# A change to a kernel

A Trainium2 kernel in Tile for eight cores. Each change is traced through the code before it is run; then its result is given, and at the end why.

## The inputs

From the reference program:

~~~python
D_MODEL = 2048
BATCH = 1
SEQ = 256
DEPTH = 1
N_HEADS = 8
HEAD_DIM = 128
N_KV_HEADS = 2
ATTN_WIDTH = N_HEADS * HEAD_DIM
KV_WIDTH = N_KV_HEADS * HEAD_DIM
IDX_HEADS = 16
IDX_DIM = 64
TOPK_MAX = 256
Q_BLOCK = 128
N_BUCKETS = 32
MAX_DISTANCE = 128
POOL_WINDOWS = (2, 4, 8, 16)
N_POOL_GROUPS = 4
POOL_WIDTH = 1024
POOL_GROUP = POOL_WIDTH // N_POOL_GROUPS
PEER_HEADS = 8
PEER_KEYS = 128
PEER_QDIM = 256
PEER_TOPK = 16
N_EXPERTS = PEER_KEYS * PEER_KEYS
PEER_CHUNK = 128
EPS = 1e-6
NEG = -1e30
SPLITS = (ATTN_WIDTH, KV_WIDTH, KV_WIDTH, IDX_HEADS * IDX_DIM, IDX_DIM, IDX_HEADS, POOL_WIDTH, D_MODEL, D_MODEL)
IN_WIDTH = sum(SPLITS)
kernel_name = 'hybrid_dsa_pool_peer_block'
_drawn_inputs = setup_float32
def setup_float32(seed: int = 0) -> dict:
    key = jax.random.key(0)
    ks = jax.random.split(key, 20)
    f32 = jnp.float32
    nrm = lambda k, shape, s: jax.random.normal(k, shape, f32) * s
    return {
        'x': nrm(ks[0], (BATCH, SEQ, D_MODEL), 1.0),
        'c': nrm(ks[1], (BATCH, D_MODEL), 1.0),
        'w_ada': nrm(ks[2], (DEPTH, D_MODEL, 6 * D_MODEL), 0.5 * D_MODEL ** -0.5),
        'b_ada': nrm(ks[3], (DEPTH, 6 * D_MODEL), 0.01),
        'g_norm1': 1.0 + nrm(ks[4], (DEPTH, D_MODEL), 0.05),
        'g_norm2': 1.0 + nrm(ks[5], (DEPTH, D_MODEL), 0.05),
        'w_in': nrm(ks[6], (DEPTH, D_MODEL, IN_WIDTH), D_MODEL ** -0.5),
        'g_q': 1.0 + nrm(ks[7], (DEPTH, HEAD_DIM), 0.05),
        'g_k': 1.0 + nrm(ks[8], (DEPTH, HEAD_DIM), 0.05),
        'rel_bias': nrm(ks[9], (N_BUCKETS, N_HEADS), 0.5),
        'pool_w': nrm(ks[10], (DEPTH, N_POOL_GROUPS, POOL_GROUP, POOL_GROUP), POOL_GROUP ** -0.5),
        'pool_scale': 1.0 + nrm(ks[11], (DEPTH, POOL_WIDTH), 0.05),
        'w_attn_br': nrm(ks[12], (DEPTH, ATTN_WIDTH, D_MODEL), ATTN_WIDTH ** -0.5),
        'w_pool_br': nrm(ks[13], (DEPTH, POOL_WIDTH, D_MODEL), POOL_WIDTH ** -0.5),
        'w_out': nrm(ks[14], (DEPTH, D_MODEL, D_MODEL), D_MODEL ** -0.5),
        'w_peer_q': nrm(ks[15], (DEPTH, D_MODEL, PEER_HEADS * PEER_QDIM), D_MODEL ** -0.5),
        'peer_keys': nrm(ks[16], (DEPTH, PEER_HEADS, 2, PEER_KEYS, PEER_QDIM // 2), (PEER_QDIM // 2) ** -0.5),
        'peer_u': nrm(ks[17], (DEPTH, N_EXPERTS, D_MODEL), D_MODEL ** -0.5),
        'peer_v': nrm(ks[18], (DEPTH, N_EXPERTS, D_MODEL), PEER_HEADS ** -0.5),
    }
def setup_float32(seed=0):
    import zlib
    import numpy as np
    out = dict(_drawn_inputs(seed))
    spreads = {}
    factors = {'b_ada': 5.24,
     'g_norm1': 4.403,
     'g_norm2': 15.885,
     'g_q': 8.0,
     'g_k': 8.0,
     'rel_bias': 3.022,
     'pool_scale': 6.214}
    for name, (base, spread) in spreads.items():
        noise = np.random.default_rng([zlib.crc32(name.encode()), seed]).standard_normal(out[name].shape)
        drawn = base * np.exp(spread * noise) if base else spread * noise
        out[name] = __import__('jax').numpy.asarray(drawn.astype(out[name].dtype))
    for name, factor in factors.items():
        out[name] = (out[name] * factor).astype(out[name].dtype)
    return out
def setup_inputs():
    return {k: jnp.asarray(v).astype(jnp.bfloat16) for k, v in setup_float32(0).items()}
~~~

## The kernel

This version passes the check below. Parts that the changes do not touch are left out, as marked.

~~~python
import math
import ml_dtypes
import numpy as np
import concourse.bass as bass
from concourse import mybir
F32 = mybir.dt.float32
BF16 = mybir.dt.bfloat16
U32 = mybir.dt.uint32
ALU = mybir.AluOpType
ACTF = mybir.ActivationFunctionType
AX = mybir.AxisListType
GROUPS = [list(range(8))]
EPS = 1e-6
ZP = 272
DEPTH = 4
def input_shard_spec():
    c = ("core_a", "core_b", "hbm")
    return {
        "w_attn_br": (None, None, c),
        "w_pool_br": (None, None, c),
        "w_out": (None, None, c),
        "w_peer_q": (None, None, c),
# ... lines 23 to 29 left out
def _bucket(dist):
    n = np.maximum(dist, 0)
    nf = np.maximum(n, 1).astype(np.float32)
    large = 16 + (np.log(nf / np.float32(16)) / math.log(8) * 16).astype(np.int32)
    return np.where(n < 16, n, np.minimum(large, 31))
def _tables():
    k = np.arange(512)
    onehot = (_bucket(255 - k)[None, :] == np.arange(32)[:, None]).astype(ml_dtypes.bfloat16)
    q, s = np.arange(256)[:, None], np.arange(256)[None, :]
    causal = np.where(s <= q, 0.0, -1e30).astype(np.float32)
    band = np.zeros((8, 256, 256), np.float32)
    for r in range(8):
        w = (2, 4, 8, 16)[r // 2]
        for t in range(256):
            st = max(t + 1 - w, 0)
            band[r, st : t + 1, t] = np.float32(1.0) / np.float32(t + 1 - st)
            band[r, t, t] -= 1.0
    eye = np.eye(128, dtype=np.float32)
    sel = np.zeros((128, 2, 96), np.float32)
    for r in range(8):
        for t in range(2):
            sel[r * 16 + np.arange(16), t, 32 + t * 16 + np.arange(16)] = 1.0
    pair = np.eye(16, dtype=np.float32).reshape(16, 8, 2).transpose(1, 0, 2).copy()
    return onehot, causal, band, np.concatenate([eye, eye[::-1]], 1), pair, sel.reshape(128, 192)
def kernel(tc, ins, outs):
    nc = tc.nc
    out = outs[0]
    onehot_np, causal_np, band_np, eye_np, pair_np, sel_np = _tables()
    onehot_d = nc.inline_tensor(onehot_np, name="tb_onehot")
    causal_d = nc.inline_tensor(causal_np, name="tb_causal")
# ... lines 60 to 63 left out
    toep_d = nc.dram_tensor("toep_scratch", [1, 512], BF16)
    pid = nc.sync.partition_id()
    vpid = nc.vector.partition_id()
    apid = nc.scalar.partition_id()
    from contextlib import ExitStack, nullcontext
    with ExitStack() as es:
        P = es.enter_context(tc.tile_pool(name="persist", bufs=1))
        W = es.enter_context(tc.tile_pool(name="work", bufs=2))
        PS = es.enter_context(tc.tile_pool(name="ps", bufs=3, space=bass.MemoryType.PSUM))
        FI = es.enter_context(tc.tile_pool(name="fi", bufs=2, space=bass.MemoryType.PSUM))
        TU = es.enter_context(tc.tile_pool(name="tu", bufs=2, space=bass.MemoryType.PSUM))
        TR = es.enter_context(tc.tile_pool(name="tr", bufs=1, space=bass.MemoryType.PSUM))
        def mmt():
            return PS.tile([128, 512], F32, name="mm", tag="mm")
        def fit():
            return FI.tile([128, 512], F32, name="fi", tag="fi")
        def p(name, shape, dt=F32):
            return P.tile(shape, dt, name=name)
        def f256(name, shape=(128, 256)):
            return W.tile(list(shape), F32, name=name, tag="f256", bufs=7)
        def g256(name, shape=(128, 256)):
            return W.tile(list(shape), F32, name=name, tag="g256", bufs=3)
        R = es.enter_context(tc.tile_pool(name="overlay", bufs=1))
        sizes = {F32: 4, BF16: 2, U32: 4}
        mid = [92672]
        def ov(off, name, shape, dt=F32, bufs=1):
            return R.tile(shape, dt, name=name, offset=off, bufs=bufs)
        def md(name, shape, dt=F32):
            n = int(np.prod(shape[1:])) * sizes[dt]
            t = ov(mid[0], name, shape, dt)
            mid[0] += -(-n // 32) * 32
            assert mid[0] <= 119296, mid[0]
            return t
        def after(d, op):
            tc.add_manual_dep(
                d.ins, op.ins.name,
                mybir.DependencyInfo(mybir.DependencyClass.Sync, mybir.DependencyReason.DATA),
                reason="behind an exchange",
            )
        bulkq = []
        def bulk(out, in_):
            with tc.issue_after(bulkq[-1].ins) if bulkq else nullcontext():
                d = nc.sync.dma_start(out=out, in_=in_)
            if len(bulkq) >= DEPTH:
                tc.add_manual_dep(
                    d.ins, bulkq[-DEPTH].ins.name,
                    mybir.DependencyInfo(mybir.DependencyClass.Sync, mybir.DependencyReason.DATA),
                    reason="bounded load queue",
                )
            bulkq.append(d)
        def bulk_j(dst, src, n=4):
            m = dst.shape[1] // n
            for i in range(n):
                bulk(dst[:, i * m : i * m + m, :], src[:, i * m : i * m + m, :])
        m1_all = p("m1_all", [128, 8, 4])
        EB = 143872
# ... lines 120 to 129 left out
        ) as cc:
            sems = iter(cc.sems)
            def bcast(dst, src, **kw):
                s = next(sems)
                n0 = len(nc.cur_bb.bb.instructions)
                inc = cc.remote_dma_broadcast_einops(dst, src, remote_sem=s, **kw)
                trig = nc.cur_bb.bb.instructions[-1]
                assert len(nc.cur_bb.bb.instructions) > n0
                cc.wait_inc(s, inc, acquire=[dst])
                return trig
# ... lines 140 to 155 left out
            ioti = W.tile([128, 128], mybir.dt.int32, name="ioti", tag="sw")
# ... lines 157 to 160 left out
            def load_ada(m, t):
                bulk_j(t, wada[:, :, bass.ds(pid * 256 + 2048 * m, 256)])
                return t
            def ada_buf(i):
                return ov(76288 + 8192 * (i % 2), f"ada{i}", [128, 16, 256], BF16)
            oh = p("oh", [32, 512], BF16)
            nc.gpsimd.dma_start(out=oh[:], in_=onehot_d[:, :])
            relb = p("relb", [32, 1], BF16)
            with nc.allow_non_contiguous_dma(reason="one column"):
                nc.gpsimd.dma_start(out=relb[:], in_=ins["rel_bias"][:, :])
            prow = p("prow", [128, 128], BF16)
            nc.vector.memset(prow[:], 0.0)
            bada = ins["b_ada"][0].rearrange("(m c) -> m c", m=6)
            for h in range(2):
                nc.sync.dma_start(out=prow[h * 6 : h * 6 + 6, :], in_=bada[:, bass.ds(pid * 256 + 128 * h, 128)])
            nc.gpsimd.dma_start(out=prow[12:28, :], in_=ins["g_norm1"][0].rearrange("(j p) -> j p", p=128))
            nc.gpsimd.dma_start(out=prow[30:31, :], in_=ins["pool_scale"][:, :])
            nc.gpsimd.dma_start(out=prow[31:32, :], in_=ins["g_q"][:, :])
            nc.gpsimd.dma_start(out=prow[32:33, :], in_=ins["g_k"][:, :])
            nc.sync.dma_start(
                out=prow[28:30, :], in_=ins["g_norm2"][0].rearrange("(j p) -> j p", p=128)[bass.ds(pid * 2, 2), :]
            )
            adas = {0: load_ada(0, ada_buf(0)), 1: load_ada(1, ada_buf(1))}
            win = ins["w_in"][0].rearrange("(j p) c -> p j c", p=128)
            wi = ov(16384, "wi", [128, 16, 208], BF16)
            bulk(wi[:, :, 128:208], win[:, :, 2560:2640])
            bulk_j(wi[:, :, 0:128], win[:, :, bass.ds(pid * 128 + 1536, 128)])
            n_m1 = len(bulkq) - 2
            pair = p("pair", [128, 2])
            nc.sync.dma_start(out=pair[64:80, :], in_=pair_d[bass.ds(pid, 1), :, :].rearrange("o p c -> (o p) c"))
            wq = ov(23040, "wq", [128, 16, 256], BF16)
            wv = ov(31232, "wv", [128, 16, 256], BF16)
            bulk_j(wq[:, :, 128:256], win[:, :, bass.ds((pid // 4) * 128 + 1024, 128)])
            bulk_j(wv[:, :, 0:128], win[:, :, bass.ds((pid // 4) * 128 + 1280, 128)])
            bulk_j(wq[:, :, 0:128], win[:, :, bass.ds(pid * 128, 128)])
            bulk_j(wv[:, :, 128:256], win[:, :, bass.ds(pid * 128 + 2640, 128)])
            with tc.issue_after(bulkq[-1].ins):
                pw = p("pw", [128, 2, 128], BF16)
                nc.sync.dma_start(out=pw[:], in_=ins["pool_w"][0, 0].rearrange("(t p) e -> p t e", p=128))
                x_own = md("x_own", [128, 2, 256], BF16)
                nc.sync.dma_start(
                    out=x_own[:], in_=ins["x"][0].rearrange("(t p) d -> p t d", p=128)[:, :, bass.ds(pid * 256, 256)]
                )
                cau = p("cau", [64, 128])
                for hf in range(2):
                    for t in range(2):
                        nc.sync.dma_start(
                            out=cau[hf * 32 + t * 16 : hf * 32 + t * 16 + 16, :],
                            in_=causal_d[bass.ds(pid * 16 + 128 * t, 16), hf * 128 : hf * 128 + 128],
                        )
                sel = p("sel", [128, 2, 96])
                nc.sync.dma_start(out=sel[:], in_=sel_d[:, :].rearrange("p (t q) -> p t q", t=2))
                band = md("band", [128, 2, 256])
                nc.sync.dma_start(out=band[:], in_=band_d[bass.ds(pid, 1), :, :].rearrange("o (t p) c -> p (o t) c", p=128))
            uview = ins["peer_u"][0].rearrange("(b p) d -> p b d", p=128)
            uns = {}
            def load_u(b):
                uns[b] = W.tile([128, 2048], BF16, name="un", tag="un", bufs=4)
                for i in range(2):
                    bulk(uns[b][:, i * 1024 : i * 1024 + 1024], uview[:, b, i * 1024 : i * 1024 + 1024])
            wg = ov(43520, "wg", [128, 16, 512], BF16)
            bulk_j(wg[:, :, 0:256], win[:, :, bass.ds(pid * 256 + 3664, 256)])
            bulk_j(wg[:, :, 256:512], win[:, :, bass.ds(pid * 256 + 5712, 256)])
            wab = ov(119296, "wab", [128, 8, 256], BF16)
            wpb = ov(123392, "wpb", [128, 8, 256], BF16)
# ... lines 226 to 229 left out
            bulk_j(wo, ins["w_out"][0].rearrange("(k p) c -> p k c", p=128))
            n_mk = len(bulkq) - 4
            adas[2] = load_ada(2, ada_buf(2))
            adas[4] = load_ada(4, ov(16384, "ada4", [128, 16, 256], BF16))
            adas[3] = load_ada(3, ov(24576, "ada3", [128, 16, 256], BF16))
            bulk_j(wpq, ins["w_peer_q"][0].rearrange("(k p) c -> p k c", p=128))
            kn = p("kn", [128, 2, 128], BF16)
            bulk(kn, ins["peer_keys"][0, 0].rearrange("t n d -> n t d"))
            for b in range(3):
                load_u(b)
            n_z = len(bulkq) - 6
            cf = p("cf", [128, 16])
            cf_act = nc.scalar.activation(cf[:], c_sb[:], ACTF.Silu)
            warm = p("warm", [128, 1])
            with tc.issue_after(cf_act.ins):
                nc.scalar.activation(warm[:], ones[:, 0:1], ACTF.Sqrt)
            cs = p("cs", [128, 16, 2], BF16)
# ... lines 247 to 250 left out
            def ada_part(ms, ps):
                for m in ms:
                    for h in range(2):
                        o = (h * 6 + m) * 2
                        for j in range(16):
                            lastmm[0] = nc.tensor.matmul(
                                ps[:, o : o + 2], adas[m][:, j, h * 128 : h * 128 + 128], cs[:, j, :],
                                start=(j == 0), stop=(j == 15),
                            )
                lo, n = min(ms), len(ms)
                psv = ps[:, 0:24].rearrange("p (h m u) -> p h m u", h=2, m=6)[:, :, lo : lo + n, :]
                dst = mod[:].rearrange("p (h m) -> p h m", h=2)[:, :, lo : lo + n]
                bb = pt[:, 0:12].rearrange("p (h m) -> p h m", h=2)[:, :, lo : lo + n]
                tmp = W.tile([128, 2, n], F32, name="adat", tag="adat")
                nc.vector.tensor_tensor(tmp[:], bb, psv[:, :, :, 0], ALU.add)
                nc.vector.tensor_add(dst, tmp[:], psv[:, :, :, 1])
            junk = ov(59904, "junk", [128, 2048], BF16)
            ssx = p("ssx", [128, 3])
            junk2 = ov(64000, "junk2", [128, 2048], BF16)
            nc.scalar.activation(junk[:], x_nat[:, 0, :], ACTF.Square, accum_out=ssx[:, 0:1])
            nc.vector.tensor_tensor_reduce(
                junk2[:, 0:1024], x_nat[:, 1, 0:1024], x_nat[:, 1, 0:1024], 1.0, 0.0, ALU.mult, ALU.add,
                accum_out=ssx[:, 1:2],
            )
            nc.scalar.activation(junk2[:, 1024:2048], x_nat[:, 1, 1024:2048], ACTF.Square, accum_out=ssx[:, 2:3])
            nc.vector.tensor_add(ssx[:, 1:2], ssx[:, 1:2], ssx[:, 2:3])
            rst = p("rst", [128, 2])
            nc.vector.tensor_scalar(rst[:], ssx[:, 0:2], 1.0 / 2048, EPS, ALU.mult, ALU.add)
            nc.scalar.activation(rst[:], rst[:], ACTF.Sqrt)
            nc.vector.reciprocal(rst[:], rst[:])
            rbp = mmt()
            for t in range(2):
                dg = W.tile([128, 128], F32, name="dg", tag="dg")
                dg_op = nc.vector.tensor_scalar_mul(dg[:], ident, rst[:, t : t + 1])
                rb_last = nc.tensor.matmul(rbp[:, t * 128 : t * 128 + 128], ones[:], dg[:], start=True, stop=True)
            rb = p("rb", [128, 256])
            rb_act = nc.scalar.copy(rb[:], rbp[:, 0:256])
            pt_ps = TR.tile([128, 128], BF16, name="trp", tag="tr")
            with tc.issue_after(rb_last.ins):
                nc.tensor.transpose(pt_ps[:], prow[:], identb[:])
            pt = p("pt", [128, 33])
            with tc.issue_after(dg_op.ins):
                nc.vector.tensor_copy(pt[:], pt_ps[:, 0:33])
            ps = fit()
            with tc.issue_after(rb_last.ins):
                nc.tensor.matmul(ps[0:1, 0:512], relb[:], oh[:], start=True, stop=True)
            trow = W.tile([1, 512], BF16, name="trow", tag="eq", bufs=1)
            with tc.issue_after(rb_act.ins):
                nc.scalar.copy(trow[:], ps[0:1, 0:512])
            nc.gpsimd.dma_start(out=toep_d[:, :], in_=trow[:])
            def keep_warm(anchor, n):
                ps = fit()
                with tc.issue_after(anchor.ins):
                    for i in range(n):
                        nc.tensor.matmul(ps[:], identb[:], iot8[:, 0:64, :], start=True, stop=True)
            ada_ps = mmt()
            ada_part([0], ada_ps)
# ... lines 308 to 321 left out
            for h in range(2):
                am = W.tile([128, 1], F32, name="am", tag="am")
                am_op = nc.vector.tensor_tensor(am[:], a1ps[h][:, 0:1], pt[:, h * 6 + 1 : h * 6 + 2], ALU.add)
                m1_copy = nc.vector.tensor_tensor(m1[:, 2 * h + 1 : 2 * h + 2], a1ps[h][:, 1:2], am[:], ALU.add)
            after(bulkq[n_m1], am_op)
            m1_trig = bcast(m1_all[:], m1[:], repeat="R p f -> S p R f")
            bias = md("bias", [128, 2, 256], BF16)
# ... lines 329 to 335 left out
            for j0 in range(0, 16, 4):
                tp = TU.tile([128, 4, 256], BF16, name="trx", tag="tu")
# ... lines 338 to 381 left out
            iw_ps = TR.tile([128, 2, 2], F32, name="iwp", tag="tr")
# ... lines 383 to 402 left out
            def emit_u(b, anchor, split=True, act_after=None):
                ut_b = ov(4096 * b, f"uT{b}", [128, 16, 128], BF16)
                for half in range(2):
                    tp = TU.tile([128, 8, 128], BF16, name="tru", tag="tu")
                    with tc.issue_after(anchor.ins):
                        for k in range(8):
                            kk = half * 8 + k
                            last = nc.tensor.transpose(tp[:, k, :], uns[b][:, kk * 128 : kk * 128 + 128], identb[:])
                    dst = ut_b[:, half * 8 : half * 8 + 8, :]
                    if half and split:
                        nc.vector.tensor_copy(dst, tp[:])
                    else:
                        with tc.issue_after(act_after.ins) if act_after else nullcontext():
                            nc.scalar.copy(dst, tp[:])
                uT[b] = ut_b
                return last
            uT = {}
            def colmajor(wt, c0, srcs):
                ps = fit()
                n = len(srcs) * 16
                i = 0
                for j in range(16):
                    for src in srcs:
                        lastmm[0] = nc.tensor.matmul(
                            ps[:, 0:256], wt[:, j, c0 : c0 + 128], src[:, j, :], start=(i == 0), stop=(i == n - 1)
                        )
                        i += 1
                return ps
# ... lines 431 to 457 left out
            for j in range(16):
                kv_last = nc.tensor.matmul(
                    vps[:, 0:64], wv[:, j, 0:128], hq[:, 0, j, :], start=(j == 0), stop=(j == 15)
                )
            v_snd = md("v_snd", [128, 64], BF16)
            nc.scalar.copy(v_snd[:], vps[:, 0:64])
            bcast(v_all[:], v_snd[:], repeat="R p t -> S p R t")
            raw, rn = head_norm(kps, 64, 1, "k", fit())
            k_snd = md("k_snd", [128, 64])
            nc.gpsimd.tensor_tensor(k_snd[:], raw[:], rn[:, 0:64], ALU.mult)
            k_trig = bcast(k_all[:], k_snd[:], repeat="R p t -> S p R t")
            scm = md("scm", [64, 128])
            sc_ps = mmt()
            def select_matmuls(anchor):
                for i in range(4):
                    hf, t = i // 2, i % 2
                    with tc.issue_after(anchor.ins):
                        last = nc.tensor.matmul(
                            sc_ps[0:64, 0:128], sel[:, t, 32 - 32 * hf : 96 - 32 * hf],
                            sc_all[:, t, hf * 128 : hf * 128 + 128], start=(i == 0), stop=(i == 3),
                        )
                return last
            q_ps = fit()
            q_half = None
            for i in range(32):
                src, j = (hh, hl)[i % 2], i // 2
                with tc.issue_after((q_half or kv_last).ins) if i in (0, 16) else nullcontext():
                    q_last = nc.tensor.matmul(
                        q_ps[:, 0:256], wq[:, j, 0:128], src[:, j, :], start=(i == 0), stop=(i == 31)
                    )
                if i == 15:
                    q_half = q_last
                    sel_last = select_matmuls(q_half)
                    q_half = sel_last
            plf = md("plf", [128, 2, 128])
            plf_ps = []
            def pool_part(t):
                ps = fit()
                for j in range(16):
                    last = nc.tensor.matmul(
                        ps[:, 0:128], hh[:, j, t * 128 : t * 128 + 128], wv[:, j, 128:256],
                        start=(j == 0), stop=(j == 15),
                    )
                plf_ps.append(ps)
                return last
            with tc.issue_after(q_last.ins):
                p0_last = pool_part(0)
            kT_ = md("kfull", [128, 4, 64])
            vT_ = md("vfull", [128, 4, 64], BF16)
            kT_copy = nc.scalar.copy(kT_[:], k_all[:, bass.ds(apid // 4 * 4, 4), :])
            with tc.issue_after(kT_copy.ins):
              vT_copy = nc.scalar.copy(vT_[:], v_all[:, bass.ds(apid // 4 * 4, 4), :])
            qraw, qrn = head_norm(q_ps, 256, 0, "q", mmt(), p0_last, vT_copy)
            q_norm = norm_mm[0].ins
            with tc.issue_after(k_trig):
                nc.gpsimd.tensor_tensor(qraw[:], qraw[:], qrn[:], ALU.mult)
            with tc.issue_after(rn_act[0].ins):
                nc.scalar.activation(warm[:], epsc[:], ACTF.Exp)
            xo = md("xo", [128, 2, 256])
            tpx = TU.tile([128, 2, 256], BF16, name="trxo", tag="tu")
            with tc.issue_after(kv_last.ins):
                for h in range(2):
                    for t in range(2):
                        nc.tensor.transpose(
                            tpx[:, h, t * 128 : t * 128 + 128], x_own[:, t, h * 128 : h * 128 + 128], identb[:]
                        )
            nc.scalar.copy(xo[:], tpx[:])
            nc.vector.tensor_tensor(scm[:], sc_ps[0:64, 0:128], cau[:], ALU.add)
            cur = scm
            m8 = p("m8", [64, 8, 8])
            for i in range(8):
                nc.vector.max(m8[:, i, :], cur[:])
                if i < 7:
                    nxt = W.tile([64, 128], F32, name="scw", tag="f256", bufs=7)
# ... lines 532 to 560 left out
            def gate(i, anchor, act_after=None):
                with tc.issue_after(anchor.ins):
                    ps = colmajor(wg, i * 128, (hh,))
                gate_last.append(lastmm[0])
                with tc.issue_after(act_after.ins) if act_after else nullcontext():
                    gate_act[0] = nc.scalar.activation(sg[:, i, :], ps[:, 0:256], ACTF.Tanh, scale=0.5)
            v_sb = md("v_sb", [128, 2, 128], BF16)
            tpv = TR.tile([128, 2, 128], BF16, name="trv", tag="tr")
# ... lines 569 to 582 left out
            for t in range(2):
                ps = lps[t]
                lg = f256("lg")
                mx = W.tile([128, 1], F32, name="mx", tag="mx")
# ... lines 587 to 593 left out
                sm = W.tile([128, 1], F32, name="sm", tag="sm")
# ... lines 595 to 599 left out
            for t in range(2):
                pe, sm = pes[t]
                nc.vector.reciprocal(sm[:], sm[:])
                pb = W.tile([128, 256], BF16, name="pb", tag="pb")
                nc.vector.tensor_scalar_mul(pb[:], pe[:], sm[:])
                tp = TR.tile([128, 2, 128], BF16, name="trp2", tag="tr")
# ... lines 606 to 644 left out
        ) as cc:
# ... lines 646 to 680 left out
            def wo_part(h, dh):
                for k in range(8):
                    last = nc.tensor.matmul(
                        wps[h][:, 0:256], wo[:, k * 2 + dh, h * 128 : h * 128 + 128], mg_all[:, dh, k, :],
                        start=(dh + k == 0), stop=(dh * 8 + k == 15),
                    )
                return last
# ... lines 688 to 692 left out
            with tc.issue_after(mg_add.ins):
                nc.vector.memset(zh[:, :, 256:ZP], 0.0)
                nc.vector.tensor_copy(zh[:, :, 256], modv[:, :, 3])
            wo_last = lastmm[0]
            for h in range(2):
                with tc.issue_after(wo_last.ins):
                    wo_last = wo_part(h, 1)
                ps = wps[h]
                nc.vector.scalar_tensor_tensor(
                    x1[:, h, :], ps[:, 0:256], gth[:, h : h + 1], xo[:, h, :], ALU.mult, ALU.add
                )
                nc.scalar.activation(zh[:, h, 0:256], x1[:, h, :], ACTF.Copy, scale=a2[:, h : h + 1])
                bcast(zh_all[:, h], zh[:, h, :], repeat="R p t -> S p R t")
                sq = f256("sq2")
                sq_act = nc.scalar.activation(sq[:], x1[:, h, :], ACTF.Square)
                sqs.append(sq)
            ss_ps = mmt()
            for h in range(2):
                nc.tensor.matmul(ss_ps[0:1, 0:256], ones[:, 0:1], sqs[h][:], start=(h == 0), stop=(h == 1))
            ss_snd = ov(EB + 9728, "ss_snd", [1, 256])
            after(bulkq[n_z], sq_act)
            nc.vector.tensor_copy(ss_snd[:], ss_ps[0:1, 0:256])
            bcast(ss_all[:], ss_snd[:], repeat="R p t -> S (R p) t")
            pqT = ov(EB + 3072, "pqT", [128, 2, 256])
            with tc.issue_after(sq_act.ins):
                nc.scalar.activation(warm[:], epsc[:], ACTF.Abs_reciprocal_sqrt)
            kT = p("kT", [128, 2, 128])
            tpk = TU.tile([128, 2, 128], BF16, name="trk", tag="tu")
            with tc.issue_after(wo_last.ins):
                for i in range(2):
                    nc.tensor.transpose(tpk[:, i, :], kn[:, i, :], identb[:])
            with tc.issue_after(sq_act.ins):
                nc.scalar.copy(kT[:], tpk[:])
            pps = [mmt(), mmt()]
            def pq_part(h, i):
                for r in range(8):
                    last = nc.tensor.matmul(
                        pps[i][:, 0:257], wpq[:, r * 2 + h, i * 128 : i * 128 + 128], zh_all[:, h, r, 0:257],
                        start=(h + r == 0), stop=(h * 8 + r == 15),
                    )
                return last
            pq_part(0, 0)
            pq_part(0, 1)
            pq_last = pq_part(1, 0)
            r2_ps = fit()
            r2_mm = nc.tensor.matmul(r2_ps[:, 0:256], ones[0:8, :], ss_all[:], start=True, stop=True)
            r2 = ov(EB + 8704, "r2", [128, 256])
            nc.scalar.activation(r2[:], r2_ps[:, 0:256], ACTF.Abs_reciprocal_sqrt, bias=epsc[:], scale=1.0 / 2048)
            with tc.issue_after(r2_mm.ins):
                pq_last = pq_part(1, 1)
            for i in range(2):
                ps = pps[i]
                nc.vector.tensor_tensor(pqT[:, i, :], ps[:, 0:256], r2[:], ALU.mult)
                bc = W.tile([128, 1], F32, name="bc", tag="bc")
                nc.vector.tensor_copy(bc[:], ps[:, 256:257])
                nc.vector.tensor_scalar_add(pqT[:, i, :], pqT[:, i, :], bc[:])
            ls_snd = ov(EB + 7168, "ls_snd", [16, 3, 256], BF16)
            for t in range(2):
                ps = mmt()
# ... lines 752 to 756 left out
                sb = f256("sub", [128, 2, 128])
                nc.scalar.copy(sb[:], ps[:, 0:256].rearrange("p (i n) -> p i n", i=2))
                v16 = W.tile([128, 2, 16], F32, name="v16", tag="v16")
                i16 = W.tile([128, 2, 16], U32, name="i16", tag="i16")
# ... lines 761 to 763 left out
                for i in range(2):
                    s2 = W.tile([128, 128], F32, name="sw", tag="sw")
# ... lines 766 to 779 left out
                b16 = W.tile([128, 16], F32, name="b16", tag="b16")
                p16 = W.tile([128, 16], U32, name="p16", tag="p16")
# ... lines 782 to 787 left out
                ab = W.tile([128, 2, 16], U32, name="ab", tag="ab")
                nc.vector.tensor_scalar(ab[:, 0, :], p16[:], 4, None, ALU.logical_shift_right)
                nc.vector.tensor_scalar(ab[:, 1, :], p16[:], 15, None, ALU.bitwise_and)
                abf = W.tile([128, 2, 16], F32, name="abf", tag="abf")
                nc.vector.tensor_copy(abf[:], ab[:])
                i16f = W.tile([128, 2, 16], F32, name="i16f", tag="i16f")
                nc.vector.tensor_copy(i16f[:], i16[:])
                lst = W.tile([128, 3, 16], BF16, name="lst", tag="lst")
                eq = W.tile([128, 2, 16, 16], F32, name="eq", tag="eq", bufs=1)
# ... lines 797 to 799 left out
                nc.vector.tensor_tensor(
                    eq[:], eq[:], i16f[:].unsqueeze(2).to_broadcast([128, 2, 16, 16]), ALU.mult
                )
                with nc.allow_low_precision(reason="whole numbers below 128"):
                    nc.vector.reduce_sum(lst[:, 0:2, :], eq[:], axis=AX.X)
                nb = W.tile([128, 1], F32, name="nb", tag="nb")
                nc.vector.tensor_scalar_mul(nb[:], b16[:, 0:1], -1.0)
                ge = W.tile([128, 16], F32, name="ge", tag="ge")
                gs = W.tile([128, 1], F32, name="gs", tag="gs")
# ... lines 809 to 811 left out
                tp = TR.tile([16, 3, 128], BF16, name="trl", tag="tr")
                for i in range(3):
                    nc.tensor.transpose(tp[:, i, :], lst[:, i, :], identb[:])
                nc.vector.tensor_copy(ls_snd[:, :, t * 128 : t * 128 + 128], tp[:])
            bcast(ls_all[:], ls_snd[:], rearrange="R k l (S t) -> S (R k) l t")
        g_all = ov(119296, "g_all", [128, 8, 16, 32], BF16)
        pieces = ((0, 0, 256), (1, 0, 128), (1, 128, 128))
        po_red = [
            ov((127488, 131584, 133632)[i], f"po_red{i}", [128, 8, n], BF16) for i, (h, t0, n) in enumerate(pieces)
        ]
        out_all = [
            ov((135680, 139776, 141824)[i], f"out_all{i}", [128, n // 128, 8, 128], BF16)
            for i, (h, t0, n) in enumerate(pieces)
        ]
        with tc.collective(
            replica_groups=GROUPS, sems=7, shared_outs=[g_all[:]] + [t[:] for t in po_red] + [t[:] for t in out_all]
        ) as cc:
            sems = iter(cc.sems)
            g_snd = ov(100864, "g_snd", [128, 8, 16, 32], BF16)
            for t0 in range(0, 32, 8):
                A1 = ov(109056, "A1", [128, 128, 8], BF16, bufs=2)
                A2 = ov(113152, "A2", [128, 128, 8], BF16, bufs=2)
                def lrow(l):
                    return ls_all[:, l, t0 : t0 + 8].unsqueeze(1).to_broadcast([128, 128, 8])
                nc.vector.tensor_tensor(A2[:], iot8[:], lrow(1), ALU.is_equal)
                nc.vector.tensor_tensor(A1[:], iot8[:], lrow(0), ALU.is_equal)
                nc.vector.tensor_tensor(A1[:], A1[:], lrow(2), ALU.mult)
                for u in range(2):
                    ps = fit()
                    for t in range(4):
                        nc.tensor.matmul(
                            ps[:, t * 128 : t * 128 + 128], A2[:, :, u * 4 + t], A1[:, :, u * 4 + t],
                            start=True, stop=True,
                        )
                    nc.scalar.copy(
                        g_snd[:].rearrange("p s i t -> p (s i) t")[:, :, t0 + u * 4 : t0 + u * 4 + 4],
                        ps[:].rearrange("p (t n) -> p n t", t=4),
                    )
            bcast(g_all[:], g_snd[:], rearrange="R p S i t -> S p R i t")
            aT = ov(92672, "aT", [128, 16, 256], BF16)
            for b in range(3, 16):
                load_u(b)
                if b == 8:
                    adas[5] = load_ada(5, ov(82944, "ada5", [128, 16, 256], BF16))
            for b in range(6):
                emit_u(b, pq_last, split=b < 3)
            uT_mm = []
            for b in range(16):
                if b >= 1 and b + 5 < 16:
                    emit_u(b + 5, uT_mm[-1], split=False)
                if b == 8:
                    with tc.issue_after(uT_mm[-1].ins):
                        ada_part([5], fit())
                    uT_mm.append(lastmm[0])
                ps = mmt()
                with tc.issue_after(uT_mm[-1].ins) if uT_mm else nullcontext():
                    for h in range(2):
                        for r in range(8):
# ... lines 870 to 872 left out
                            )
                uT_mm.append(um)
                ub = W.tile([128, 1], F32, name="ub", tag="ub")
                nc.vector.tensor_copy(ub[:], ps[:, 256:257])
                ut = g256("ut")
                nc.vector.tensor_tensor(ut[:], ps[:, 0:256], r2[:], ALU.mult)
                nc.scalar.activation(aT[:, b, :], ut[:], ACTF.Gelu, bias=ub[:])
            vview = ins["peer_v"][0].rearrange("(b p) d -> p b d", p=128)
            vb = {}
            order = (12, 13, 14, 15, 0, 1, 2, 3, 4, 5, 6, 7, 8, 9, 10, 11)
            for b in order:
                off = 4096 * b if b < 12 else 74240 + 4096 * (b - 12)
                vb[b] = ov(off, f"v{b}", [128, 8, 2, 128], BF16)
                bulk(vb[b][:].rearrange("p r h c -> p (r h c)"), vview[:, b, :])
            gt_ps = fit()
            for h in range(2):
                dg = W.tile([128, 128], F32, name="dg2", tag="dg")
                nc.vector.tensor_scalar_mul(dg[:], ident, modv[:, h, 5:6])
                nc.tensor.matmul(gt_ps[:, h * 128 : h * 128 + 128], ones[:], dg[:], start=True, stop=True)
            gtb = ov(118272, "gtb", [128, 256])
            nc.scalar.copy(gtb[:], gt_ps[:, 0:256])
            x1_ps = fit()
            for t in range(2):
                for h in range(2):
                    nc.tensor.transpose(
                        x1_ps[:, t * 256 + h * 128 : t * 256 + h * 128 + 128], x1[:, h, t * 128 : t * 128 + 128], ident
                    )
            x1t = ov(EB + 5120, "x1t", [128, 2, 256])
            nc.scalar.copy(x1t[:], x1_ps[:].rearrange("p (t c) -> p t c", t=2))
            for b in order:
                nc.vector.tensor_mul(
                    aT[:, b, :].rearrange("p (r t) -> p r t", r=8), aT[:, b, :].rearrange("p (r t) -> p r t", r=8),
                    g_all[:, :, b, :],
                )
            held = []
            for i, (h, t0, n) in enumerate(pieces):
                snd = ov((109056, 113152, 115200)[i], f"po_snd{i}", [128, 8, n], BF16)
                for r in range(8):
                    ps = mmt()
                    with tc.issue_after(sum_last.ins) if i and r >= 5 else nullcontext():
                        for q, b in enumerate(order):
                            nc.tensor.matmul(
                                ps[:, 0:n], vb[b][:, r, h, :], aT[:, b, t0 : t0 + n], start=(q == 0), stop=(q == 15)
                            )
                    if r % 2:
                        evac = nc.vector.tensor_copy(snd[:, r, :], ps[:, 0:n])
                    else:
                        nc.scalar.copy(snd[:, r, :], ps[:, 0:n])
                bcast(po_red[i][:], snd[:], rearrange="R p S t -> S p R t")
                nt = n // 128
                o_fin = ov((117248, 117760, 118016)[i], f"o_fin{i}", [128, nt, 128], BF16)
                fps = FI.tile([128, nt, 128], F32, name="fin", tag="fi")
                for t in range(nt):
                    for r in range(8):
                        sum_last = nc.tensor.matmul(
                            fps[:, t, :], po_red[i][:, r, t * 128 : t * 128 + 128], identb[:],
                            start=(r == 0), stop=(r == 7),
                        )
                    tmp = f256("fint", [128, 128])
                    nc.vector.tensor_tensor(tmp[:], fps[:, t, :], gtb[:, h * 128 : h * 128 + 128], ALU.mult)
                    nc.vector.tensor_add(
                        o_fin[:, t, :], tmp[:], x1t[:, t0 // 128 + t, h * 128 : h * 128 + 128]
                    )
                bcast(out_all[i][:], o_fin[:], repeat="R p t c -> S p t R c")
                for d in held:
                    tc.add_manual_dep(
                        d.ins, evac.ins.name,
                        mybir.DependencyInfo(mybir.DependencyClass.Sync, mybir.DependencyReason.DATA),
                        reason="after the last exchange has started",
                    )
                held = []
                for t in range(nt):
                    lo = t0 + t * 128
                    d = nc.sync.dma_start(
                        out=out[0][lo : lo + 128, :].rearrange("p (r h c) -> p r h c", r=8, h=2)[:, :, h, :],
                        in_=out_all[i][:, t, :, :],
                    )
                    if i == 1:
                        held.append(d)
~~~

## The check

Each version is built for the chip and then run in the instruction-level simulator with its race detector on. The run must end, and the outputs must be finite and agree with the reference within bounds. A version can fail by a data race, a semaphore race, a deadlock, NaN or inf, wrong values, a read of memory that it has not written, or a refusal by the build. The simulator fills memory that was never written with NaN and refuses most reads of bytes that still belong to an earlier tile. Tile gives a tile its slot at its first write; tiles of one tag take their slots in the order in which the code first writes them, while other ready work may be reordered; a deadlock over slots is found when the kernel is built.

## Change 1, to the kernel above

~~~diff
--- before.py
+++ after.py
@@ -50,7 +50,7 @@
         for t in range(2):
             sel[r * 16 + np.arange(16), t, 32 + t * 16 + np.arange(16)] = 1.0
     pair = np.eye(16, dtype=np.float32).reshape(16, 8, 2).transpose(1, 0, 2).copy()
-    return onehot, causal, band, np.concatenate([eye, eye[::-1]], 1), pair, sel.reshape(128, 192)
+    return onehot, causal, band.astype(ml_dtypes.bfloat16), np.concatenate([eye, eye[::-1]], 1), pair, sel.reshape(128, 192)
 def kernel(tc, ins, outs):
     nc = tc.nc
     out = outs[0]
@@ -197,10 +197,6 @@
             with tc.issue_after(bulkq[-1].ins):
                 pw = p("pw", [128, 2, 128], BF16)
                 nc.sync.dma_start(out=pw[:], in_=ins["pool_w"][0, 0].rearrange("(t p) e -> p t e", p=128))
-                x_own = md("x_own", [128, 2, 256], BF16)
-                nc.sync.dma_start(
-                    out=x_own[:], in_=ins["x"][0].rearrange("(t p) d -> p t d", p=128)[:, :, bass.ds(pid * 256, 256)]
-                )
                 cau = p("cau", [64, 128])
                 for hf in range(2):
                     for t in range(2):
@@ -210,7 +206,7 @@
                         )
                 sel = p("sel", [128, 2, 96])
                 nc.sync.dma_start(out=sel[:], in_=sel_d[:, :].rearrange("p (t q) -> p t q", t=2))
-                band = md("band", [128, 2, 256])
+                band = md("band", [128, 2, 256], BF16)
                 nc.sync.dma_start(out=band[:], in_=band_d[bass.ds(pid, 1), :, :].rearrange("o (t p) c -> p (o t) c", p=128))
             uview = ins["peer_u"][0].rearrange("(b p) d -> p b d", p=128)
             uns = {}
@@ -237,7 +233,7 @@
             bulk(kn, ins["peer_keys"][0, 0].rearrange("t n d -> n t d"))
             for b in range(3):
                 load_u(b)
-            n_z = len(bulkq) - 6
+            n_z = len(bulkq) - 7
             cf = p("cf", [128, 16])
             cf_act = nc.scalar.activation(cf[:], c_sb[:], ACTF.Silu)
             warm = p("warm", [128, 1])
@@ -291,6 +287,9 @@
             pt = p("pt", [128, 33])
             with tc.issue_after(dg_op.ins):
                 nc.vector.tensor_copy(pt[:], pt_ps[:, 0:33])
+            x_own = md("x_own", [128, 2, 256], BF16)
+            with tc.issue_after(rb_act.ins):
+                nc.scalar.copy(x_own[:], x_nat[:, :, bass.ds(apid * 256, 256)])
             ps = fit()
             with tc.issue_after(rb_last.ins):
                 nc.tensor.matmul(ps[0:1, 0:512], relb[:], oh[:], start=True, stop=True)
@@ -489,7 +488,7 @@
                     q_half = q_last
                     sel_last = select_matmuls(q_half)
                     q_half = sel_last
-            plf = md("plf", [128, 2, 128])
+            plf = md("plf", [128, 2, 128], BF16)
             plf_ps = []
             def pool_part(t):
                 ps = fit()
@@ -723,6 +722,15 @@
                     nc.tensor.transpose(tpk[:, i, :], kn[:, i, :], identb[:])
             with tc.issue_after(sq_act.ins):
                 nc.scalar.copy(kT[:], tpk[:])
+            x1_ps = fit()
+            for t in range(2):
+                for h in range(2):
+                  with tc.issue_after(wo_last.ins):
+                    nc.tensor.transpose(
+                        x1_ps[:, t * 256 + h * 128 : t * 256 + h * 128 + 128], x1[:, h, t * 128 : t * 128 + 128], ident
+                    )
+            x1t = ov(EB + 5120, "x1t", [128, 2, 256])
+            nc.scalar.copy(x1t[:], x1_ps[:].rearrange("p (t c) -> p t c", t=2))
             pps = [mmt(), mmt()]
             def pq_part(h, i):
                 for r in range(8):
@@ -815,16 +823,17 @@
                 nc.vector.tensor_copy(ls_snd[:, :, t * 128 : t * 128 + 128], tp[:])
             bcast(ls_all[:], ls_snd[:], rearrange="R k l (S t) -> S (R k) l t")
         g_all = ov(119296, "g_all", [128, 8, 16, 32], BF16)
-        pieces = ((0, 0, 256), (1, 0, 128), (1, 128, 128))
+        pieces = ((0, 0, 256), (1, 0, 128), (1, 128, 64), (1, 192, 64))
         po_red = [
-            ov((127488, 131584, 133632)[i], f"po_red{i}", [128, 8, n], BF16) for i, (h, t0, n) in enumerate(pieces)
+            ov((127488, 131584, 133632, 134656)[i], f"po_red{i}", [128, 8, n], BF16)
+            for i, (h, t0, n) in enumerate(pieces)
         ]
         out_all = [
-            ov((135680, 139776, 141824)[i], f"out_all{i}", [128, n // 128, 8, 128], BF16)
+            ov((135680, 139776, 141824, 142848)[i], f"out_all{i}", [min(n, 128), -(-n // 128), 8, 128], BF16)
             for i, (h, t0, n) in enumerate(pieces)
         ]
         with tc.collective(
-            replica_groups=GROUPS, sems=7, shared_outs=[g_all[:]] + [t[:] for t in po_red] + [t[:] for t in out_all]
+            replica_groups=GROUPS, sems=9, shared_outs=[g_all[:]] + [t[:] for t in po_red] + [t[:] for t in out_all]
         ) as cc:
             sems = iter(cc.sems)
             g_snd = ov(100864, "g_snd", [128, 8, 16, 32], BF16)
@@ -853,12 +862,12 @@
                 load_u(b)
                 if b == 8:
                     adas[5] = load_ada(5, ov(82944, "ada5", [128, 16, 256], BF16))
-            for b in range(6):
+            for b in range(4):
                 emit_u(b, pq_last, split=b < 3)
             uT_mm = []
             for b in range(16):
-                if b >= 1 and b + 5 < 16:
-                    emit_u(b + 5, uT_mm[-1], split=False)
+                if b >= 1 and b + 3 < 16:
+                    emit_u(b + 3, uT_mm[-1], split=False)
                 if b == 8:
                     with tc.issue_after(uT_mm[-1].ins):
                         ada_part([5], fit())
@@ -891,61 +900,54 @@
                 nc.tensor.matmul(gt_ps[:, h * 128 : h * 128 + 128], ones[:], dg[:], start=True, stop=True)
             gtb = ov(118272, "gtb", [128, 256])
             nc.scalar.copy(gtb[:], gt_ps[:, 0:256])
-            x1_ps = fit()
-            for t in range(2):
-                for h in range(2):
-                    nc.tensor.transpose(
-                        x1_ps[:, t * 256 + h * 128 : t * 256 + h * 128 + 128], x1[:, h, t * 128 : t * 128 + 128], ident
-                    )
-            x1t = ov(EB + 5120, "x1t", [128, 2, 256])
-            nc.scalar.copy(x1t[:], x1_ps[:].rearrange("p (t c) -> p t c", t=2))
             for b in order:
                 nc.vector.tensor_mul(
                     aT[:, b, :].rearrange("p (r t) -> p r t", r=8), aT[:, b, :].rearrange("p (r t) -> p r t", r=8),
                     g_all[:, :, b, :],
                 )
-            held = []
+            last_piece = len(pieces) - 1
             for i, (h, t0, n) in enumerate(pieces):
-                snd = ov((109056, 113152, 115200)[i], f"po_snd{i}", [128, 8, n], BF16)
+                snd = ov((109056, 113152, 115200, 116224)[i], f"po_snd{i}", [128, 8, n], BF16)
                 for r in range(8):
                     ps = mmt()
-                    with tc.issue_after(sum_last.ins) if i and r >= 5 else nullcontext():
+                    with tc.issue_after(sum_last.ins) if i and r >= (5 if i == 1 else 6) else nullcontext():
                         for q, b in enumerate(order):
                             nc.tensor.matmul(
                                 ps[:, 0:n], vb[b][:, r, h, :], aT[:, b, t0 : t0 + n], start=(q == 0), stop=(q == 15)
                             )
                     if r % 2:
-                        evac = nc.vector.tensor_copy(snd[:, r, :], ps[:, 0:n])
+                        nc.vector.tensor_copy(snd[:, r, :], ps[:, 0:n])
                     else:
                         nc.scalar.copy(snd[:, r, :], ps[:, 0:n])
                 bcast(po_red[i][:], snd[:], rearrange="R p S t -> S p R t")
-                nt = n // 128
-                o_fin = ov((117248, 117760, 118016)[i], f"o_fin{i}", [128, nt, 128], BF16)
-                fps = FI.tile([128, nt, 128], F32, name="fin", tag="fi")
-                for t in range(nt):
-                    for r in range(8):
-                        sum_last = nc.tensor.matmul(
-                            fps[:, t, :], po_red[i][:, r, t * 128 : t * 128 + 128], identb[:],
-                            start=(r == 0), stop=(r == 7),
-                        )
+                tok = min(n, 128)
+                o_fin = ov((117248, 117760, 118016, 118144)[i], f"o_fin{i}", [tok, -(-n // 128), 128], BF16)
+                if i < last_piece:
+                    tree = po_red[i]
+                    for m in (4, 2, 1):
+                        nxt = ov(100864 + {4: 0, 2: 4096, 1: 6144}[m], f"sum{m}_{i}", [128, m, n])
+                        nc.vector.tensor_tensor(nxt[:], tree[:, 0:m, :], tree[:, m : 2 * m, :], ALU.add)
+                        tree = nxt
+                for t in range(-(-n // 128)):
+                    fps = FI.tile([tok, 128], F32, name="fin", tag="fi")
+                    if i < last_piece:
+                        sum_last = nc.tensor.transpose(fps[:], tree[:, 0, t * 128 : t * 128 + tok], ident)
+                    else:
+                        for r in range(8):
+                            sum_last = nc.tensor.matmul(
+                                fps[:], po_red[i][:, r, :], identb[:], start=(r == 0), stop=(r == 7)
+                            )
+                    p0 = (t0 + t * 128) % 128
+                    tt = (t0 + t * 128) // 128
                     tmp = f256("fint", [128, 128])
-                    nc.vector.tensor_tensor(tmp[:], fps[:, t, :], gtb[:, h * 128 : h * 128 + 128], ALU.mult)
+                    nc.vector.tensor_tensor(tmp[0:tok, :], fps[:], gtb[0:tok, h * 128 : h * 128 + 128], ALU.mult)
                     nc.vector.tensor_add(
-                        o_fin[:, t, :], tmp[:], x1t[:, t0 // 128 + t, h * 128 : h * 128 + 128]
+                        o_fin[:, t, :], tmp[0:tok, :], x1t[p0 : p0 + tok, tt, h * 128 : h * 128 + 128]
                     )
                 bcast(out_all[i][:], o_fin[:], repeat="R p t c -> S p t R c")
-                for d in held:
-                    tc.add_manual_dep(
-                        d.ins, evac.ins.name,
-                        mybir.DependencyInfo(mybir.DependencyClass.Sync, mybir.DependencyReason.DATA),
-                        reason="after the last exchange has started",
-                    )
-                held = []
-                for t in range(nt):
+                for t in range(-(-n // 128)):
                     lo = t0 + t * 128
-                    d = nc.sync.dma_start(
-                        out=out[0][lo : lo + 128, :].rearrange("p (r h c) -> p r h c", r=8, h=2)[:, :, h, :],
+                    nc.sync.dma_start(
+                        out=out[0][lo : lo + tok, :].rearrange("p (r h c) -> p r h c", r=8, h=2)[:, :, h, :],
                         in_=out_all[i][:, t, :, :],
                     )
-                    if i == 1:
-                        held.append(d)
~~~

### Trace

1. The hunks in order.
- `_tables`: band returned as bf16.
- `x_own`: the DMA load is removed; it is now `nc.scalar.copy` from `x_nat` at `apid * 256`, after `rb_act`.
- `band` and `plf`: bf16 `md` tiles.
- `n_z`: 6 becomes 7, an anchor index into `bulkq`.
- `x1_ps` and `x1t`: moved before `pps`; `fi` tag, `EB + 5120`.
- `pieces`: four instead of three; `po_red`, `out_all`, `sems=9`, all in the overlay.
- `emit_u`: lead of 3 instead of 5.
- Tail: f32 add trees at 100864 and up, transposes or matmuls into `fps`, partition slices `p0`, the `held` dependencies dropped.

2. Band and plf. The band tile is bf16 and `inline_tensor` now holds bf16, so the `nc.sync` DMA does not cast, as an HWDGE load must not. Their consuming matmuls are in left-out lines. The two shrinkages are 1024 and 512 bytes of `md`, so its limit comes no closer. Values 1/w for w = 2, 4, 8, 16 are exact in bf16; the early rows (1/3, 1/5 and so on) round slightly, a small relative loss.

3. `x_own`. `x_nat[:, 0, :]` is read by a Square activation as 2048 columns, so `x_nat` holds x by token partition. A copy of `[128, 2, 256]` at `apid * 256` gives the bytes the DMA gave. The ACT-side register `apid` exists. The first reader is the `tpx` transpose, far later, and Tile orders it on the write. The `md` offset moves because the allocation now comes later; no name is read before its definition. This one is closed by `nc.scalar.copy(x_own[:], ...)`.

4. `n_z = len(bulkq) - 7`. Three `load_u` calls add 6 entries, so the index is the last `kn` load instead of the first u load. It is a valid element, and an earlier load waits behind `sq_act`. `kn` then waits for `sq_act`; its consumer `tpk` feeds `kT`, which `sq_act` does not need. No cycle there.

5. `x1t` move. `x1` is written for h = 0, 1 before this point, so the transposes have data. `ident` is f32 and `x1_ps` is one 2 KiB bank from `fi` (512 columns). The later `r2_ps = fit()` takes the other slot. `x1t` spans EB+5120 to EB+7168; `pqT` ends at EB+5120 and `ls_snd` starts at EB+7168. Those do not touch.

6. `emit_u`. The first loop makes b = 0..3; the main loop at b = 1 makes 4, at b = 6 makes 9, at b = 12 makes 15. Every block exists three trips before use. `un` has 4 slots and block b is transposed in order, so loads 4 onward wait for releases that come. `uT15` ends at 65536, clear of `ada5` at 82944.

7. Add trees. Offsets: m=4 at 100864, 4·256·4 = 4096 bytes, end 104960; m=2 at 104960, 2048 bytes, end 107008; m=1 at 107008, 1024 bytes, end 108032. `aT` ends at 92672 + 8192 = 100864 and the send buffers start at 109056. The range is the former `g_snd`, whose users precede. Piece 0 adds `[128,4,256]` bf16 halves into f32, then 2, then 1; the last transpose of `tree[:, 0, 0:128]` to `[128,128]` is legal, and for i = 2 it gives `[64,128]`. Clean.

8. `po_red`. Sizes 8·n·2: 4096, 2048, 1024, 1024. Ranges 127488–131584, –133632, –134656, –135680. Exactly abutting. Semaphores: one for `g_all`, four `po_red`, four `out_all`, giving 9, which equals `sems=9`.

9. `out_all`. Does halving n halve the bytes per partition? The shape is `[min(n, 128), -(-n // 128), 8, 128]`.
- i=0: [128, 2, 8, 128], 4096 bytes, 135680–139776.
- i=1: [128, 1, 8, 128], 2048 bytes, 139776–141824.
- i=2: [64, 1, 8, 128], still 1·8·128·2 = 2048 bytes, 141824–143872.
- i=3: the same 2048 bytes, starting at 142848, ending at 144896.

Halving the tokens halved the partitions, not the row. Pieces 2 and 3 share 142848–143872 on partitions 0–63, and piece 3 also runs 1024 bytes into `EB` = 143872, whose first occupants are in left-out lines.

10. Consequence of the overlap. Both tiles are in `shared_outs=[...] + [t[:] for t in out_all]` of one `tc.collective`, so both must belong to this core while peers may write them. The overlay works by giving a range to a new tile once the earlier tile is released, and a release depends on all accessors. `out_all[2]` is last read by its `nc.sync.dma_start` to `out`, inside the collective after piece 2's exchange. If the entry claims every shared output, the claim of `out_all[3]` needs that read finished, and the read needs the entry passed: a cycle over slots, found at build. If claims came only at `cc.wait_inc(..., acquire=[dst])`, a fast peer could send piece 3 while this core still reads piece 2, which is a race. The body of the collective is not printed; declaring the outputs up front favours the first reading.

11. Partition slices. For i=3, t0=192: `p0` = 64, `tt` = 1. The add takes `tmp[0:tok, :]` (start partition 0) and `x1t[64:128, 1, ...]` (start partition 64), both SBUF. For i=2, `p0` is 0 and the starts agree. The Trainium skill's VectorE page warns that two SBUF inputs starting in different quadrants can hang with a later instruction, and that the compiler back end refuses a `tensor_tensor` whose SBUF input starts differ (NCC_IBIR297). Tile adds waits against the hang. By that page this is a possible second fault, met after scheduling.

12. Dropped `held` dependencies only ordered output stores later; the stores still depend on the `out_all` wait. The last piece's `po_red[3][:, r, :]` times `identb` gives `[64,128]`, right for `fps`.

13. Weighing. The overlap in step 9 is certain on every schedule; the scheduler meets it before lowering reaches the operand of step 11. The forecast is a build-time deadlock over the overlay slots of `out_all[2]` and `out_all[3]`, with a build refusal over the partition-64 add as the next likeliest, and a race on the shared bytes after that.

Verdict before the run: it deadlocks (chance of passing: 6 in 100).

### Result

The version deadlocked.

~~~text
concourse.bass_interp.DeadlockException: Deadlock detected!
Tile out_all3_1355 (needed by I-1356, InstRemoteDMABroadcastHostgenTriggerAnt from kernel.py::835) is waiting for a slot of tag 'offset=142848 bytes=2048 bufs=1 align_bytes=32' of pool 'overlay' (bufs=1); live tiles on the bytes of that tag's free slots: out_all2_1354.
If tiles on the same bytes must be live at the same time, give one of them other bytes, for example with offset= or a larger ring window.
Core 0, ins I-1427, InstRemoteDMABroadcastHostgenTriggerAnt from kernel.py::135 deadlocked waiting for instruction I-1356, InstRemoteDMABroadcastHostgenTriggerAnt from kernel.py::835 to complete in instruction I-1427
Core 0, ins I-1428, InstRemoteWaitInc from kernel.py::138 deadlocked waiting for instruction I-1356, InstRemoteDMABroadcastHostgenTriggerAnt from kernel.py::835 to complete in instruction I-1428
Core 0, ins I-1428, InstRemoteWaitInc from kernel.py::138 deadlocked waiting for instruction I-1427, InstRemoteDMABroadcastHostgenTriggerAnt from kernel.py::135 to complete in instruction I-1428
Core 0, ins I-2239, InstTensorTensor from kernel.py::904 deadlocked waiting for instruction I-1428, InstRemoteWaitInc from kernel.py::138 to complete in instruction I-2239
Core 0, ins I-2239, InstTensorTensor from kernel.py::904 deadlocked waiting for instruction I-1427, InstRemoteDMABroadcastHostgenTriggerAnt from kernel.py::135 to complete in instruction I-2239
Core 0, ins I-2240, InstTensorTensor from kernel.py::904 deadlocked waiting for instruction I-1428, InstRemoteWaitInc from kernel.py::138 to complete in instruction I-2240
Core 0, ins I-2240, InstTensorTensor from kernel.py::904 deadlocked waiting for instruction I-1427, InstRemoteDMABroadcastHostgenTriggerAnt from kernel.py::135 to complete in instruction I-2240
Core 0, ins I-2241, InstTensorTensor from kernel.py::904 deadlocked waiting for instruction I-1427, InstRemoteDMABroadcastHostgenTriggerAnt
~~~

## Trying a fix

Steps 9 and 10 found this: the message's `out_all3_1355`, offset 142848 with bytes=2048, is claimed by I-1356 while `out_all2_1354` is live. The same slip puts `o_fin3` (118144–118400) over `o_fin2` and `gtb`. Dead `pqT` bytes suit `out_all3`; step 11's operands also get one start.

~~~diff
--- before.py
+++ after.py
@@ -830,5 +830,5 @@
         ]
         out_all = [
-            ov((135680, 139776, 141824, 142848)[i], f"out_all{i}", [min(n, 128), -(-n // 128), 8, 128], BF16)
+            ov((135680, 139776, 141824, EB + 3072)[i], f"out_all{i}", [min(n, 128), -(-n // 128), 8, 128], BF16)
             for i, (h, t0, n) in enumerate(pieces)
         ]
@@ -922,5 +922,5 @@
                 bcast(po_red[i][:], snd[:], rearrange="R p S t -> S p R t")
                 tok = min(n, 128)
-                o_fin = ov((117248, 117760, 118016, 118144)[i], f"o_fin{i}", [tok, -(-n // 128), 128], BF16)
+                o_fin = ov((117248, 117760, 118016, 108032)[i], f"o_fin{i}", [tok, -(-n // 128), 128], BF16)
                 if i < last_piece:
                     tree = po_red[i]
@@ -941,7 +941,9 @@
                     tt = (t0 + t * 128) // 128
                     tmp = f256("fint", [128, 128])
-                    nc.vector.tensor_tensor(tmp[0:tok, :], fps[:], gtb[0:tok, h * 128 : h * 128 + 128], ALU.mult)
+                    nc.vector.tensor_tensor(
+                        tmp[p0 : p0 + tok, :], fps[:], gtb[p0 : p0 + tok, h * 128 : h * 128 + 128], ALU.mult
+                    )
                     nc.vector.tensor_add(
-                        o_fin[:, t, :], tmp[0:tok, :], x1t[p0 : p0 + tok, tt, h * 128 : h * 128 + 128]
+                        o_fin[:, t, :], tmp[p0 : p0 + tok, :], x1t[p0 : p0 + tok, tt, h * 128 : h * 128 + 128]
                     )
                 bcast(out_all[i][:], o_fin[:], repeat="R p t c -> S p t R c")
~~~

`out_all3` takes 146944–148992, exactly the bytes of `pqT`, whose readers likely all precede the entry, and ends where `x1t` starts. `o_fin3` takes 108032–108288, above the trees and below `po_snd`. Rows of `gtb` are equal, so reading it at `p0` keeps the values, and the add's SBUF inputs now start together. The risks are an unprinted tile on the `pqT` bytes and a fault that the deadlock hid; a pass is likely. Chance of passing: 80 in 100.

The patched version passed the check.

The pass confirms that `EB + 3072` frees `out_all3` of `out_all2`; the patched version was not run on a chip. The patch cures the fault for the check and gives up no part of the change. That the `pqT` bytes are free at the entry was partly a guess at left-out lines; the pass shows only that no tile on them had to stay live there, because an overlapping tile whose uses can end first is simply waited for. Neither the `o_fin3` move nor the hunk that starts the operands at `p0` was tested alone.

## Why change 1 failed

The deciding rule is in the message: tiles that must be live at the same time need different bytes. Here I-1356, the entry of one `tc.collective`, claims every tile in `shared_outs`, while `out_all2` is freed only after its store to `out`, inside that collective.

Before the change, the sizes 4096, 2048 and 2048 matched the offsets 135680, 139776 and 141824 exactly, so the three pieces abutted without sharing a byte.

On a chip. The build stops while the instructions are being ordered, so no program exists and nothing reaches a chip.

The trace in hindsight. Step 9 decided it, and step 10 reached the same cycle at the collective's entry. Step 10 rested on unprinted collective code; the message settles that the claim comes at entry. It names only `out_all2` as live, so the EB tenants that step 9 left open were not the blocker it reports.

Step 6's "Every block exists three trips before use" holds only for blocks 3 to 15: blocks 0 to 2 are made just ahead of the loop, which is still in time. Recounted, the `po_red` ranges, the nine semaphores and the tree ranges all hold.

Steps 11 and 13 expect a refusal over the partition-64 add. The failing run stopped before it could show one, and the patched version starts both SBUF inputs at `p0`. The Trainium skill's VectorE page says that the compiler back end refuses such an add.

The trace never summed `o_fin`: `o_fin3` at 118144–118400 overlaps `o_fin2` up to 118272 and `gtb` from 118272. The message does not name this overlap, and the patched version moves `o_fin3` to 108032–108288. From the printed order, `o_fin3` is first written after the last read of `gtb`, and it could wait for the send of `o_fin2`, so a deadlock from it alone is not shown.

To carry over. When a piece with hand-set overlay offsets is split, recompute each tile's bytes per partition from its free dimensions: fewer partitions save none, and every tile listed together in `shared_outs` needs its own range.
